# A change to a kernel

A Trainium2 kernel in Tile. Each change is traced through the code before it is run; then its result is given, and at the end why.

## The inputs

From the reference program:

~~~python
D_MODEL = 1024
BATCH = 1
SEQ = 512
DEPTH = 2
CHUNK = 64
QBLK = 128
POOL_WINDOWS = (2, 4, 8, 16)
POOL_GROUP = D_MODEL // 8
POOL_WIDTH = POOL_GROUP * len(POOL_WINDOWS)
DSA_HEADS = 8
DSA_HEAD_DIM = D_MODEL // 16
DSA_WIDTH = DSA_HEADS * DSA_HEAD_DIM
KV_RANK = D_MODEL // 8
IDX_HEADS = 4
IDX_DIM = D_MODEL // 16
TOPK_MAX = 256
MIX_WIDTH = POOL_WIDTH + DSA_WIDTH
EVEN_SPLITS = (POOL_WIDTH,
               POOL_WIDTH + DSA_WIDTH,
               POOL_WIDTH + DSA_WIDTH + KV_RANK,
               POOL_WIDTH + DSA_WIDTH + KV_RANK + IDX_HEADS * IDX_DIM,
               POOL_WIDTH + DSA_WIDTH + KV_RANK + IDX_HEADS * IDX_DIM + IDX_DIM)
EVEN_IN = EVEN_SPLITS[-1] + IDX_HEADS
GDN_HEADS = 8
GDN_HEAD_DIM = D_MODEL // GDN_HEADS
GDN_WIDTH = GDN_HEADS * GDN_HEAD_DIM
SHORT_CONV = 4
ODD_SPLITS = (3 * GDN_WIDTH, 4 * GDN_WIDTH, 4 * GDN_WIDTH + GDN_HEADS)
ODD_IN = 4 * GDN_WIDTH + 2 * GDN_HEADS
D_FF = (8 * D_MODEL // 3) // 128 * 128
FFN_CONV = 3
~~~

The reference program's inputs, by name, type and shape:

~~~text
x: float32 [1, 512, 1024]
c: float32 [1, 1024]
e_mod_w: float32 [1, 1024, 3072]
e_mod_b: float32 [1, 3072]
e_w_in: float32 [1, 1024, 1476]
e_pool_w: float32 [1, 4, 128, 128]
e_pool_scale: float32 [1, 512]
e_kv_norm: float32 [1, 128]
e_w_uk: float32 [1, 8, 128, 64]
e_w_uv: float32 [1, 8, 128, 64]
e_w_out: float32 [1, 1024, 1024]
e_ln_g: float32 [1, 1024]
e_ln_b: float32 [1, 1024]
o_mod_w: float32 [1, 1024, 3072]
o_mod_b: float32 [1, 3072]
o_w_in: float32 [1, 1024, 4112]
o_conv_w: float32 [1, 4, 3072]
o_a_log: float32 [1, 8]
o_dt_bias: float32 [1, 8]
o_out_norm: float32 [1, 128]
o_w_out: float32 [1, 1024, 1024]
o_ln_g: float32 [1, 1024]
o_ln_b: float32 [1, 1024]
f_mod_w: float32 [2, 1024, 3072]
f_mod_b: float32 [2, 3072]
f_w_up: float32 [2, 1024, 5376]
f_conv_w: float32 [2, 3, 5376]
f_conv_b: float32 [2, 5376]
f_w_down: float32 [2, 2688, 1024]
f_ln_g: float32 [2, 1024]
f_ln_b: float32 [2, 1024]
~~~

## The kernel

This version passes the check below.

~~~python
import math
from contextlib import ExitStack
import concourse.bass as bass
import concourse.tile as tile
from concourse import bass_utils, mybir
from concourse.masks import make_identity, make_lower_triangular, make_upper_triangular
from concourse._compat import with_exitstack
F32 = mybir.dt.float32
F32R = mybir.dt.float32r
AF = mybir.ActivationFunctionType
ALU = mybir.AluOpType
P = 128
S = 512
D = 1024
NB = S // P
KC = D // P
DFF = 2688
NF = DFF // P
ALPHA = 4.0 ** 0.25
LN_EPS = 1e-5
RMS_EPS = 1e-6
class Trunk:
    def __init__(self, ctx, tc, a, out, subs):
        self.tc, self.nc, self.a, self.out, self.subs = tc, tc.nc, a, out, subs
        pool = lambda name, **k: ctx.enter_context(tc.tile_pool(name=name, **k))
        self.const = pool("const", bufs=1)
        self.sm = pool("small", bufs=2)
        self.big = pool("big", bufs=1)
        self.psum = pool("psum", bufs=5, space=bass.MemoryType.PSUM)
        self.dram = pool("scratch", bufs=1, space=bass.MemoryType.DRAM)
        self.uid = 0
        self.gens = []
    def nm(self, s):
        self.uid += 1
        return f"{s}_{self.uid}"
    def go(self, gen, rate=1):
        self.gens.append((gen, rate))
    def pump(self, n=1):
        for _ in range(n):
            for item in list(self.gens):
                for _ in range(item[1]):
                    if next(item[0], self) is self:
                        self.gens.remove(item)
                        break
    def drain(self):
        while self.gens:
            self.pump()
    BUFS = {"wr": 3, "wh": 5, "wl": 5, "h4": 8, "g4": 14, "t": 4, "c": 5, "sub": 1, "x": 4, "xn": 2, "gate": 1, "mr": 1, "acc": 1}
    def b(self, tag, shape, dt=F32):
        return self.big.tile(shape, dt, tag=tag, name=self.nm(tag), bufs=self.BUFS[tag])
    def s(self, shape, tag, dt=F32, bufs=2):
        return self.sm.tile(shape, dt, tag=tag, name=self.nm(tag), bufs=bufs)
    def ps(self, tag="chain"):
        return self.psum.tile([P, 512], F32, tag=tag, name=self.nm(tag), bufs={"main": 5, "chain": 3}[tag])
    def split(self, src, shape, htag, ltag, lo_eng=None):
        nc = self.nc
        hi, lo = self.b(htag, shape, F32R), self.b(ltag, shape, F32R)
        nc.scalar.activation(hi, src, AF.Copy)
        (lo_eng or nc.vector).tensor_tensor(lo, src, hi.bitcast(F32), op=ALU.subtract)
        return hi, lo
    def mm3(self, ps, l, r, start, stop):
        mm = self.nc.tensor.matmul
        mm(ps, l[0], r[0], start=start, stop=False)
        mm(ps, l[0], r[1], start=False, stop=False)
        mm(ps, l[1], r[0], start=False, stop=stop)
    def load_w(self, src, c0, n=P, lo_eng=None):
        raw = self.b("wr", [P, KC, n])
        self.nc.sync.dma_start(raw, src[:, c0:c0 + n].rearrange("(k p) n -> p k n", p=P))
        return self.split(raw, [P, KC, n], "wh", "wl", lo_eng)
    def load_rows(self, src, r0):
        raw = self.b("wr", [P, D])
        self.nc.sync.dma_start(raw, src[r0:r0 + P, :])
        return self.split(raw, [P, D], "wh", "wl")
    def proj(self, ps, w, h, cols=slice(0, S), ks=range(KC)):
        for k in ks:
            self.mm3(ps[:, cols], [t[:, k, :] for t in w], [t[k // 2][:, k % 2, cols] for t in h], k == 0, k == KC - 1)
    def projs(self, src, tiles, h, start=None, lo_eng=None):
        nc = self.nc
        first = 4 if start is None else 5
        ws, pss = [], []
        if start is None:
            for t in tiles[:first]:
                ws.append(self.load_w(src, *t))
                pss.append(self.ps("main"))
            for half in (slice(0, S // 2), slice(S // 2, S)):
                for t, w, p in zip(tiles, ws, pss):
                    self.proj(p[:t[1]], w, h, half)
        else:
            done = [0] * first
            for b in range(4):
                next(start)
                for t in tiles[len(ws):min(first, len(ws) + 2)]:
                    ws.append(self.load_w(src, *t, nc.gpsimd))
                    pss.append(self.ps("main"))
                for n, (t, w, p) in enumerate(zip(tiles, ws, pss)):
                    self.proj(p[:t[1]], w, h, ks=range(done[n], 2 * b + 2))
                    done[n] = 2 * b + 2
        AHEAD = 2
        ahead = [self.load_w(src, *t, lo_eng) for t in tiles[first:first + AHEAD]]
        for t, p in zip(tiles, pss):
            yield p[:t[1]]
        for n in range(first, len(tiles)):
            m = tiles[n][1]
            p = self.ps("main")
            self.proj(p[:m], ahead.pop(0), h)
            if n + AHEAD < len(tiles):
                ahead.append(self.load_w(src, *tiles[n + AHEAD], lo_eng))
            yield p[:m]
    def load_x(self, tb):
        t = self.b("x", [P, D])
        self.nc.sync.dma_start(t, self.a["x"][0, tb * P:(tb + 1) * P, :])
        return t
    def columns(self, parts, name):
        nc = self.nc
        st = self.s([P, P], "stage")
        nc.gpsimd.memset(st, 0.0)
        r = 0
        for ap, n in parts:
            nc.scalar.dma_start(st[r:r + n, :], ap)
            r += n
        p = self.ps()
        nc.tensor.transpose(p[:, :P], st, self.ident)
        o = self.const.tile([P, r], F32, name=name)
        nc.vector.tensor_copy(o[:, :r], p[:, :r])
        return o
    def setup(self):
        nc, a, c = self.nc, self.a, self.const
        self.xs = []
        for tb in range(NB):
            self.xs.append(self.load_x(tb))
        self.ident = c.tile([P, P], F32, name="ident")
        make_identity(nc, self.ident)
        self.junk = c.tile([P, P], F32, name="junk")
        self.ones = c.tile([P, P], F32, name="ones")
        nc.vector.memset(self.ones, 1.0)
        self.mhalf = c.tile([P, 32], F32, name="mhalf")
        nc.vector.memset(self.mhalf, -0.5)
        self.cs = self.columns([(a["c"][0].rearrange("(k p) -> k p", p=P), KC)], "cs")
        nc.scalar.activation(self.cs[:, :KC], self.cs[:, :KC], AF.Silu)
        parts = []
        for i, (kind, l) in enumerate(self.subs):
            parts.append((a[kind + "_mod_b"][l, 0:2 * D].rearrange("(r p) -> r p", p=P), 16))
            parts.append((a[kind + "_ln_g"][l].rearrange("(r p) -> r p", p=P), 8))
            parts.append((a[kind + "_ln_b"][l].rearrange("(r p) -> r p", p=P), 8))
        self.pc = self.columns(parts, "pc")
    def mod_acc(self, i, j):
        nc = self.nc
        kind, l = self.subs[i]
        w = self.a[kind + "_mod_w"][l]
        acc = self.b("acc", [P, D])
        for k in range(KC):
            raw = self.b("mr", [P, D])
            nc.sync.dma_start(raw, w[k * P:(k + 1) * P, j * D:(j + 1) * D])
            if self.mod_off_dve:
                r = acc if k == 0 else raw
                nc.scalar.activation(r, raw, AF.Copy, scale=self.cs[:, k:k + 1])
                if k:
                    nc.gpsimd.tensor_tensor(acc, acc, r, op=ALU.add)
            elif k == 0:
                nc.vector.tensor_scalar(acc, raw, self.cs[:, 0:1], None, op0=ALU.mult)
            else:
                nc.vector.scalar_tensor_tensor(acc, raw, self.cs[:, k:k + 1], acc, op0=ALU.mult, op1=ALU.add)
            yield
        return acc
    def mod_cols(self, i, j):
        nc = self.nc
        acc = yield from self.mod_acc(i, j)
        o = self.s([P, KC], f"modc{j}")
        for q in range(2):
            self.sum_rows(acc[:, q * 512:(q + 1) * 512], o[:, 4 * q:4 * q + 4])
            yield
        nc.vector.tensor_tensor(o, o, self.pc[:, 32 * i + 8 * j:32 * i + 8 * j + 8], op=ALU.add)
        return o
    def sum_rows(self, acc, out):
        n = out.shape[1]
        p = self.ps()
        for k in range(n):
            self.nc.tensor.transpose(p[:, k * P:(k + 1) * P], acc[:, k * P:(k + 1) * P], self.ident)
        self.nc.vector.tensor_reduce(out, p[:, :n * P].rearrange("p (k n) -> p k n", n=P), op=ALU.add, axis=mybir.AxisListType.X)
    def mod_gb(self, i):
        nc = self.nc
        sc = yield from self.mod_cols(i, 1)
        sh = yield from self.mod_cols(i, 0)
        G = self.s([P, KC], "G")
        nc.vector.tensor_scalar(G, sc, 1.0, None, op0=ALU.add)
        B = sh
        if i > 0:
            c0 = 32 * (i - 1) + 16
            B = self.s([P, KC], "B")
            nc.vector.tensor_tensor(B, self.pc[:, c0 + 8:c0 + 16], G, op=ALU.mult)
            nc.vector.tensor_tensor(B, B, sh, op=ALU.add)
            nc.vector.tensor_tensor(G, G, self.pc[:, c0:c0 + 8], op=ALU.mult)
        self.GB = (G, B)
    def mod_gate(self, i):
        nc = self.nc
        kind, l = self.subs[i]
        row = self.b("xn", [1, D])
        nc.scalar.dma_start(row, self.a[kind + "_mod_b"][l:l + 1, 2 * D:3 * D])
        acc = yield from self.mod_acc(i, 2)
        nc.gpsimd.tensor_tensor(acc[0:1, :], acc[0:1, :], row, op=ALU.add)
        g = self.b("gate", [P, D])
        for h in range(2):
            p = self.ps()
            nc.tensor.matmul(p, self.ones, acc[:, h * 512:(h + 1) * 512], start=True, stop=True)
            nc.scalar.activation(g[:, h * 512:(h + 1) * 512], p, AF.Copy)
        self.gate = g
    def side(self, i):
        yield from self.mod_gate(i)
        if i + 1 < len(self.subs):
            yield from self.mod_gb(i + 1)
    def new_h(self):
        return ([self.b("h4", [P, 2, S], F32R) for _ in range(4)], [self.b("h4", [P, 2, S], F32R) for _ in range(4)])
    def make_h(self, tb, xn, h):
        nc = self.nc
        G, B = self.GB
        cols = slice(tb * P, (tb + 1) * P)
        for q in range(2):
            p = self.ps()
            t = self.b("c", [P, 4, P])
            for c in range(4):
                k = 4 * q + c
                nc.tensor.transpose(p[:, c * P:(c + 1) * P], xn[:, k * P:(k + 1) * P], self.ident)
                nc.vector.tensor_scalar(t[:, c, :], p[:, c * P:(c + 1) * P], G[:, k:k + 1], B[:, k:k + 1], op0=ALU.mult, op1=ALU.add)
            for j in range(2):
                hi, lo = h[0][2 * q + j][:, :, cols], h[1][2 * q + j][:, :, cols]
                nc.scalar.activation(hi, t[:, 2 * j:2 * j + 2, :], AF.Copy)
                nc.vector.tensor_tensor(lo, t[:, 2 * j:2 * j + 2, :], hi.bitcast(F32), op=ALU.subtract)
    def start(self, h):
        nc = self.nc
        kind, l = self.subs[0]
        w = self.a[kind + "_mod_w"][l]
        for b in range(4):
            col = []
            for j in (1, 0):
                accs = []
                for q in range(2):
                    raw = self.b("g4", [P, 4, 256])
                    c0 = j * D + b * 256
                    nc.sync.dma_start(raw, w[q * 512:(q + 1) * 512, c0:c0 + 256].rearrange("(k p) n -> p k n", p=P))
                    off_dve = (j, q) == (0, 1)
                    if q == 0 or off_dve:
                        acc = self.b("c", [P, 256])
                        accs.append(acc)
                    for k in range(4):
                        c = self.cs[:, 4 * q + k:4 * q + k + 1]
                        first = k == 0 and (q == 0 or off_dve)
                        if off_dve:
                            r = acc if first else self.b("c", [P, 256])
                            nc.scalar.activation(r, raw[:, k, :], AF.Copy, scale=c)
                            if not first:
                                nc.gpsimd.tensor_tensor(acc, acc, r, op=ALU.add)
                        elif first:
                            nc.vector.tensor_scalar(acc, raw[:, k, :], c, None, op0=ALU.mult)
                        else:
                            nc.vector.scalar_tensor_tensor(acc, raw[:, k, :], c, acc, op0=ALU.mult, op1=ALU.add)
                for other in accs[:-1]:
                    nc.vector.tensor_tensor(acc, acc, other, op=ALU.add)
                o = self.s([P, 2], f"sc{j}")
                self.sum_rows(acc, o)
                nc.vector.scalar_tensor_tensor(o, o, float(j), self.pc[:, 8 * j + 2 * b:8 * j + 2 * b + 2], op0=ALU.add, op1=ALU.add)
                col.append(o)
            for k in range(2):
                p = self.ps()
                for tb in range(NB):
                    nc.tensor.transpose(p[:, tb * P:(tb + 1) * P], self.xs[tb][:, (2 * b + k) * P:(2 * b + k + 1) * P], self.ident)
                t = self.b("t", [P, S])
                nc.scalar.activation(t, p, AF.Identity, scale=col[0][:, k:k + 1], bias=col[1][:, k:k + 1])
                hi, lo = h[0][b][:, k, :], h[1][b][:, k, :]
                nc.scalar.activation(hi, t, AF.Copy)
                nc.vector.tensor_tensor(lo, t, hi.bitcast(F32), op=ALU.subtract)
            yield
    def epilogue(self, i, tb, pair, h):
        nc = self.nc
        x = self.xs[tb]
        if tb == 0:
            kind, l = self.subs[i]
            self.lng, self.lnb = self.b("acc", [P, D]), self.b("mr", [P, D])
            nc.sync.dma_start(self.lng, self.a[kind + "_ln_g"][l:l + 1, :].partition_broadcast(P))
            nc.sync.dma_start(self.lnb, self.a[kind + "_ln_b"][l:l + 1, :].partition_broadcast(P))
        st = self.s([P, 2, 6], "st")
        for q in range(2):
            c = slice(q * 512, (q + 1) * 512)
            t = self.b("c", [P, 512])
            nc.vector.tensor_tensor(t, pair[q], self.gate[:, c], op=ALU.mult)
            nc.vector.scalar_tensor_tensor(x[:, c], x[:, c], ALPHA, t, op0=ALU.mult, op1=ALU.add)
            nc.vector.bn_stats(st[:, q, :], x[:, c])
        mv = self.s([P, 2], "mv")
        nc.vector.bn_aggr(mv, st)
        r = self.s([P, 1], "rstd")
        nc.vector.tensor_scalar(r, mv[:, 1:2], LN_EPS, None, op0=ALU.add)
        nc.gpsimd.tensor_tensor(r, r, self.mhalf[:, 0:1], op=ALU.pow)
        xn = self.b("xn", [P, D])
        nc.vector.tensor_scalar(xn, x, mv[:, 0:1], r, op0=ALU.subtract, op1=ALU.mult)
        if h is not None:
            self.make_h(tb, xn, h)
        nc.gpsimd.tensor_tensor(x, xn, self.lng, op=ALU.mult)
        nc.gpsimd.tensor_tensor(x, x, self.lnb, op=ALU.add)
        if h is None:
            nc.sync.dma_start(self.out[0, tb * P:(tb + 1) * P, :], x)
    def ffn(self, i, l, h):
        nc, a = self.nc, self.a
        cw = self.columns([(a["f_conv_w"][l].rearrange("k (n p) -> (k n) p", p=P), 3 * 2 * NF)], f"cw{i}")
        cb = self.columns([(a["f_conv_b"][l].rearrange("(n p) -> n p", p=P), 2 * NF)], f"cb{i}")
        self.go(self.side(i), 2)
        gs = [self.b("g4", [P, 2, S]) for _ in range((NF + 1) // 2)]
        av = []
        tiles = [(n * P, P) for f in range(NF) for n in (f, NF + f)]
        for (c0, _), p in zip(tiles, self.projs(a["f_w_up"][l], tiles, h, self.begin)):
            n = c0 // P
            t = self.b("t", [P, S])
            nc.scalar.activation(t, p, AF.Identity, bias=cb[:, n:n + 1], scale=cw[:, 4 * NF + n:4 * NF + n + 1])
            for k in (1, 2):
                nc.vector.scalar_tensor_tensor(t[:, k:], p[:, :S - k], cw[:, 2 * NF * (2 - k) + n:2 * NF * (2 - k) + n + 1],
                                               t[:, k:], op0=ALU.mult, op1=ALU.add)
            av.append(t)
            if len(av) == 2:
                f = n - NF
                nc.scalar.activation(av[0], av[0], AF.Silu)
                nc.vector.tensor_tensor(gs[f // 2][:, f % 2, :], av[0], av[1], op=ALU.mult)
                av = []
                self.pump()
        self.drain()
        hn = self.new_h() if i + 1 < len(self.subs) else None
        pss = [[self.ps("chain" if 2 * tb + q < 3 else "main") for q in range(2)] for tb in range(NB)]
        LAST = 3
        def mms(tb, f, w, g):
            for q in range(2):
                self.mm3(pss[tb][q], [t[:, f % 2, tb * P:(tb + 1) * P] for t in g],
                         [t[:, q * 512:(q + 1) * 512] for t in w], f == 0, f == NF - 1)
        late = []
        for j in range(len(gs)):
            n = min(2, NF - 2 * j)
            tag = ("wh", "wl") if j == 0 else ("h4", "h4") if j < len(gs) - 3 else ("g4", "g4")
            g = self.split(gs[j][:, :n, :], [P, n, S], *tag)
            for f in range(2 * j, 2 * j + n):
                w = self.load_rows(a["f_w_down"][l], f * P)
                if f < NF - LAST:
                    for tb in range(NB):
                        mms(tb, f, w, g)
                else:
                    late.append((f, w, g))
        for tb in range(NB):
            for f, w, g in late:
                mms(tb, f, w, g)
            self.epilogue(i, tb, pss[tb], hn)
        return hn
    def run(self):
        self.setup()
        h = self.new_h()
        for i, (kind, l) in enumerate(self.subs):
            self.begin = self.start(h) if i == 0 else None
            self.mod_off_dve = kind == "e"
            h = {"e": self.even, "o": self.odd, "f": self.ffn}[kind](i, l, h)
    def out_proj(self, i, wsrc, lhs):
        kept = self.BUFS["wh"]
        pss = {}
        def mms(tb, f, w, start, stop):
            for q in range(2):
                self.mm3(pss[tb][q], lhs(tb, f), [t[:, q * 512:(q + 1) * 512] for t in w], start, stop)
        w = [self.load_rows(wsrc, f * P) for f in range(2)]
        for tb in (0, 1):
            pss[tb] = [self.ps("main") for _ in range(2)]
        for f in range(KC):
            for tb in (0, 1):
                mms(tb, f, w[f], f == 0, f == KC - 1)
            if f + 2 < KC:
                w.append(self.load_rows(wsrc, (f + 2) * P))
            yield
        hn = self.hn = self.new_h() if i + 1 < len(self.subs) else None
        for tb in (0, 1):
            self.epilogue(i, tb, pss[tb], hn)
        res = range(KC - kept, KC)
        for tb in (2, 3):
            pss[tb] = [self.ps("main") for _ in range(2)]
            for f in res:
                mms(tb, f, w[f], f == res[0], False)
        for f in range(KC - kept):
            w[f] = self.load_rows(wsrc, f * P)
        for tb in (2, 3):
            for f in range(KC - kept):
                mms(tb, f, w[f], False, f == KC - kept - 1)
            self.epilogue(i, tb, pss[tb], hn)
    def even(self, i, l, h):
        nc, a = self.nc, self.a
        mm, tr = nc.tensor.matmul, nc.tensor.transpose
        NEG = -1e30
        PAD = 16
        kvn = self.s([P, P], "kvn", bufs=1)
        nc.scalar.dma_start(kvn, a["e_kv_norm"][l:l + 1, :].partition_broadcast(P))
        psc = self.columns([(a["e_pool_scale"][l].rearrange("(g p) -> g p", p=P), 4)], "psc")
        inv = self.s([P, 16], "inv", bufs=1)
        for t in range(15):
            nc.gpsimd.memset(inv[:, t:t + 1], 1.0 / (t + 1))
        mb0 = self.s([P, P], "mb0", bufs=1)
        nc.gpsimd.memset(mb0, 0.0)
        nc.gpsimd.memset(mb0[:64, 64:], NEG)
        tiles = [(1152, P), (1280, P), (1408, 68), (1024, P)] + [(512 + j * P, P) for j in range(4)] + [(j * P, P) for j in (3, 2, 1, 0)]
        out = self.projs(a["e_w_in"][l], tiles, h, self.begin, nc.gpsimd)
        qi = self.b("g4", [P, 2, S])
        for j in range(2):
            nc.scalar.activation(qi[:, j, :], next(out), AF.Copy)
        p = next(out)
        ki = self.b("t", [P, S])
        nc.scalar.activation(ki[:64], p[:64], AF.Copy)
        nc.scalar.dma_start(ki[64:], ki[:64])
        wr = self.b("t", [P, S])
        nc.scalar.activation(wr[64:68, :], p[64:68], AF.Copy, scale=1.0 / 16)
        wi = self.s([P, 16], "wi", bufs=1)
        mb12 = self.b("g4", [P, 5, P])
        mb = [mb0, mb12[:, :2, :].rearrange("p c n -> p (c n)"), mb12[:, 2:, :].rearrange("p c n -> p (c n)"), self.b("c", [P, S])]
        def topk():
            for tb in range(1, NB):
                acc = mb[tb]
                for r in range(16):
                    m8 = self.s([P, 8], "m8")
                    nc.vector.max(m8, acc)
                    nc.vector.match_replace(acc, m8, acc, -3e38)
                    if r % 8 == 7:
                        yield
                nc.vector.tensor_scalar(acc, acc, -2e38, NEG, op0=ALU.is_gt, op1=ALU.mult)
        def scores():
            p = self.ps()
            for tb in range(NB):
                tr(p[:, 4 * tb:4 * tb + 4], wr[64:68, tb * P:(tb + 1) * P], self.ident[64:68, 64:68])
            nc.vector.tensor_copy(wi, p[:, :16])
            for tb in range(1, NB):
                n = (tb + 1) * P
                acc = mb[tb]
                for ih in (0, 2, 1, 3):
                    b0 = (ih % 2) * 64
                    p = self.ps("main")
                    mm(p[:, :n], qi[b0:b0 + 64, ih // 2, tb * P:(tb + 1) * P], ki[b0:b0 + 64, :n], start=True, stop=True)
                    r = self.b("c", [P, S])
                    nc.scalar.activation(r[:, :n], p[:, :n], AF.Relu)
                    s = wi[:, 4 * tb + ih:4 * tb + ih + 1]
                    if ih == 0:
                        nc.vector.tensor_scalar(acc, r[:, :n], s, None, op0=ALU.mult)
                    else:
                        nc.vector.scalar_tensor_tensor(acc, r[:, :n], s, acc, op0=ALU.mult, op1=ALU.add)
                nc.vector.memset(acc[:64, n - 64:n], NEG)
                if tb == 1:
                    self.go(topk())
                yield
        ck = self.b("g4", [P, 2, S])
        ckn, cknT = ck[:, 0, :].rearrange("p (j r) -> p j r", r=P), ck[:, 1, :]
        ct = self.b("t", [P, S])
        nc.scalar.activation(ct, next(out), AF.Copy)
        def latent():
            p = self.ps()
            ss = self.s([P, NB], "ss")
            for tb in range(NB):
                c = slice(tb * P, (tb + 1) * P)
                tr(p[:, c], ct[:, c], self.ident)
                nc.scalar.activation(self.junk, p[:, c], AF.Square, accum_out=ss[:, tb:tb + 1])
            nc.vector.tensor_scalar(ss, ss, 1.0 / P, RMS_EPS, op0=ALU.mult, op1=ALU.add)
            nc.gpsimd.tensor_tensor(ss, ss, self.mhalf[:, :NB], op=ALU.pow)
            for tb in range(NB):
                nc.vector.scalar_tensor_tensor(ckn[:, tb, :], p[:, tb * P:(tb + 1) * P], ss[:, tb:tb + 1], kvn, op0=ALU.mult, op1=ALU.mult)
            yield
            p = self.ps()
            for tb in range(NB):
                tr(p[:, tb * P:(tb + 1) * P], ckn[:, tb, :], self.ident)
            nc.scalar.activation(cknT, p, AF.Copy)
        qT = [self.b("g4", [P, 2, S]) for _ in range(2)]
        wv = self.b("g4", [P, 8, 64])
        wt = self.b("xn", [P, 2, 4, P])
        wkT, wp = wt[:, 0], wt[:, 1]
        nc.sync.dma_start(wp, a["e_pool_w"][l].rearrange("g c d -> c g d"))
        wk = self.b("xn", [P, 8, 64])
        nc.sync.dma_start(wk, a["e_w_uk"][l].rearrange("h r d -> r h d"))
        nc.sync.dma_start(wv, a["e_w_uv"][l].rearrange("h r d -> r h d"))
        def uk():
            p = self.ps()
            for j in range(4):
                tr(p[:, j * P:(j + 1) * P], wk[:, 2 * j:2 * j + 2, :], self.ident)
            nc.scalar.activation(wkT, p.rearrange("p (j r) -> p j r", r=P), AF.Copy)
            yield
        self.go(scores())
        self.go(latent())
        self.go(uk())
        self.go(self.side(i), 2)
        for j in range(4):
            nc.scalar.activation(qT[j // 2][:, j % 2, :], next(out), AF.Copy)
            self.pump()
        ql = [self.b("x", [P, 2, S]) for _ in range(4)]
        def qlat(j):
            for e in range(2):
                p = self.ps()
                mm(p, wkT[64 * e:64 * e + 64, j, :], qT[j // 2][64 * e:64 * e + 64, j % 2, :], start=True, stop=True)
                nc.scalar.activation(ql[j][:, e, :], p, AF.Copy)
            yield
        yh = [self.b("g4", [P, 2, S], F32R) for _ in range(4)]
        yl = [self.b("g4", [P, 2, S], F32R) for _ in range(4)]
        def attend(tb, j, gap):
            n = (tb + 1) * P
            cols = slice(tb * P, n)
            lgs = self.b("h4", [P, 2, n])
            for e in range(2):
                p = self.ps("main")
                mm(p[:, :n], ql[j][:, e, cols], cknT[:, :n], start=True, stop=True)
                lg = lgs[:, e, :]
                mx = self.s([P, 2], "mx", bufs=12)
                nc.vector.tensor_tensor_reduce(lg, p[:, :n], mb[tb], 1.0, -3e38, op0=ALU.add, op1=ALU.max, accum_out=mx[:, 0:1])
                nc.vector.tensor_scalar(mx[:, 0:1], mx[:, 0:1], -0.125, None, op0=ALU.mult)
                nc.scalar.activation(lg, lg, AF.Exp, bias=mx[:, 0:1], scale=0.125, accum_out=mx[:, 1:2])
                nc.vector.reciprocal(mx[:, 1:2], mx[:, 1:2])
                nc.gpsimd.tensor_scalar(lg, lg, mx[:, 1:2], 1.0, op0=ALU.mult, op1=ALU.mult)
            for _ in range(gap):
                yield
            pT = self.b("h4", [P, tb + 1, 2, P])
            for e in range(2):
                p = self.ps()
                for c in range(tb + 1):
                    tr(p[:, c * P:(c + 1) * P], lgs[:, e, c * P:(c + 1) * P], self.ident)
                nc.scalar.activation(pT[:, :, e, :], p[:, :n].rearrange("p (c t) -> p c t", t=P), AF.Copy)
            yield
            p = self.ps()
            for c in range(tb + 1):
                mm(p[:, :2 * P], ckn[:, c, :], pT[:, c, :, :], start=c == 0, stop=c == tb)
            oT = self.b("c", [P, 2, P])
            nc.scalar.activation(oT, p[:, :2 * P], AF.Copy)
            yield
            p = self.ps()
            for e in range(2):
                mm(p[64 * e:64 * e + 64, :P], wv[:, 2 * j + e, :], oT[:, e, :], start=True, stop=True)
            hi, lo = yh[2 + j // 2][:, j % 2, cols], yl[2 + j // 2][:, j % 2, cols]
            nc.scalar.activation(hi, p[:, :P], AF.Copy)
            nc.vector.tensor_tensor(lo, p[:, :P], hi.bitcast(F32), op=ALU.subtract)
        def pooled(gi, p):
            u = self.b("g4", [P, PAD + S])
            nc.gpsimd.memset(u[:, :PAD], 0.0)
            nc.scalar.activation(u[:, PAD:], p, AF.Copy)
            src = u
            for st in range(gi + 1):
                lag = 1 << st
                dst = self.b("g4", [P, PAD + S])
                nc.gpsimd.memset(dst[:, :lag], 0.0)
                nc.gpsimd.tensor_tensor(dst[:, lag:], src[:, lag:], src[:, :PAD + S - lag], op=ALU.add)
                src = dst
            w = 2 << gi
            m = self.b("t", [P, S])
            nc.vector.scalar_tensor_tensor(m, src[:, PAD:], 1.0 / w, u[:, PAD:], op0=ALU.mult, op1=ALU.subtract)
            nc.vector.tensor_tensor(m[:, :w - 1], src[:, PAD:PAD + w - 1], inv[:, :w - 1], op=ALU.mult)
            nc.vector.tensor_tensor(m[:, :w - 1], m[:, :w - 1], u[:, PAD:PAD + w - 1], op=ALU.subtract)
            for _ in range(3):
                yield
            p = self.ps()
            mm(p, wp[:, gi, :], m, start=True, stop=True)
            hi, lo = yh[gi // 2][:, gi % 2, :], yl[gi // 2][:, gi % 2, :]
            nc.scalar.activation(hi, p, AF.Copy, scale=psc[:, gi:gi + 1])
            nc.vector.scalar_tensor_tensor(lo, p, psc[:, gi:gi + 1], hi.bitcast(F32), op0=ALU.mult, op1=ALU.subtract)
        for gi in (3, 2, 1, 0):
            self.go(pooled(gi, next(out)))
            self.pump()
        for j in range(4):
            self.go(qlat(j))
            self.pump()
        for tb in (0, 1):
            for j in range(4):
                self.go(attend(tb, j, 3))
                self.pump()
        first = self.out_proj(i, a["e_w_out"][l], lambda tb, f: [t[f // 2][:, f % 2, tb * P:(tb + 1) * P] for t in (yh, yl)])
        for j in range(4):
            self.go(attend(2, j, 2))
            self.pump()
        for j in range(4):
            self.go(attend(3, j, 1))
            self.pump()
            next(first)
            next(first)
        self.drain()
        self.xs = [self.load_x(tb) for tb in range(NB)]
        for _ in first:
            pass
        return self.hn
    def odd(self, i, l, h):
        nc, a = self.nc, self.a
        win = a["o_w_in"][l]
        H = 8
        mm, tr = nc.tensor.matmul, nc.tensor.transpose
        def k1(name, n=P):
            return self.s([P, n], name, bufs=1)
        def bc(ap, n):
            return ap.unsqueeze(2).to_broadcast([P, ap.shape[1], n])
        def over(ap, m):
            return ap.unsqueeze(1).to_broadcast([P, m, ap.shape[1]])
        up, low, inc, off32 = k1("up"), k1("low"), k1("inc"), k1("off32")
        make_upper_triangular(nc, up, 1.0)
        make_lower_triangular(nc, low, 1.0, diag=False)
        make_lower_triangular(nc, inc, 1.0)
        nc.gpsimd.memset(off32, 0.0)
        for q in (0, 2):
            nc.gpsimd.memset(off32[32 * q + 32:32 * q + 64, 32 * q:32 * q + 32], 1.0)
        cw = self.columns([(a["o_conv_w"][l].rearrange("k (n p) -> (k n) p", p=P), 96)], "ocw")
        onb, dtb, alg = k1("onb"), k1("dtb", H), k1("alg", H)
        nc.scalar.dma_start(onb, a["o_out_norm"][l:l + 1, :].partition_broadcast(P))
        nc.scalar.dma_start(dtb, a["o_dt_bias"][l:l + 1, :].partition_broadcast(P))
        nc.scalar.dma_start(alg, a["o_a_log"][l:l + 1, :].partition_broadcast(P))
        NH = NB * H
        z, e = k1("z", 64), k1("e", 64)
        beta, t1, t2, t3, g = (k1(n, NH) for n in ("beta", "t1", "t2", "t3", "g"))
        ex = k1("ex", 3 * NH)
        eg, er, el = ex[:, :NH], ex[:, NH:2 * NH], ex[:, 2 * NH:]
        ssk, ssq = k1("ssk", NH), k1("ssq", NH)
        rk, c2, br2, rb, fq = (k1(n, NH) for n in ("rk", "c2", "br2", "rb", "fq"))
        hcol = lambda t, hd: t.rearrange("p (t h) -> p t h", h=H)[:, :, hd]
        th = lambda t: t.rearrange("p (t h) -> p t h", h=H)
        v4 = lambda p: p.rearrange("p (t s) -> p t s", s=P)
        pc = lambda t, n: t[:, n * P:(n + 1) * P]
        dram = lambda name, shape: self.dram.tile(shape, F32, name=name)
        dec_d, a_d, x_d = dram("dec_d", [H, P, S]), dram("a_d", [H, NB, P, P]), dram("x_d", [NB, NH, 32, 32])
        vb_d, og_d, kd_d, at_d = (dram(n, [NB, P, D]) for n in ("vb_d", "og_d", "kd_d", "at_d"))
        put = lambda d, hd, t: nc.sync.dma_start(d[:, :, hd * P:(hd + 1) * P].rearrange("t p d -> p t d"), t)
        def scalars(p):
            ba = self.b("c", [16, S])
            nc.scalar.activation(ba, p, AF.Copy)
            p = self.ps()
            for tb in range(NB):
                tr(p[:, 16 * tb:16 * tb + 16], ba[:, tb * P:(tb + 1) * P], self.ident[:16, :16])
            p4 = p[:, :64].rearrange("p (t x h) -> p t x h", x=2, h=H)
            z4 = z.rearrange("p (x t h) -> p t x h", x=2, h=H)
            nc.vector.tensor_copy(z4[:, :, 0, :], p4[:, :, 0, :])
            nc.vector.tensor_tensor(z4[:, :, 1, :], p4[:, :, 1, :], over(dtb, NB), op=ALU.add)
            bz, az, be, ae = z[:, :NH], z[:, NH:], e[:, :NH], e[:, NH:]
            nc.vector.scalar_tensor_tensor(e, z, -1.0, z, op0=ALU.mult, op1=ALU.min)
            nc.scalar.activation(e, e, AF.Exp)
            nc.scalar.activation(alg, alg, AF.Exp)
            nc.vector.tensor_scalar(t1, ae, 2.0, None, op0=ALU.add)
            nc.vector.reciprocal(t1, t1)
            nc.vector.tensor_tensor(t1, t1, ae, op=ALU.mult)
            nc.vector.tensor_tensor(t2, t1, t1, op=ALU.mult)
            nc.vector.tensor_scalar(t3, t2, 1.0 / 17, None, op0=ALU.mult)
            for n in (15, 13, 11, 9, 7, 5, 3):
                nc.vector.scalar_tensor_tensor(t3, t3, 1.0 / n, t2, op0=ALU.add, op1=ALU.mult)
            nc.vector.scalar_tensor_tensor(t3, t3, 1.0, t1, op0=ALU.add, op1=ALU.mult)
            nc.vector.tensor_scalar(az, az, 0.0, None, op0=ALU.max)
            nc.vector.scalar_tensor_tensor(t3, t3, 2.0, az, op0=ALU.mult, op1=ALU.add)
            nc.vector.scalar_tensor_tensor(th(g), th(t3), -1.0, over(alg, NB), op0=ALU.mult, op1=ALU.mult)
            p = self.ps()
            for n, m in enumerate((up, low, self.ones)):
                mm(p[:, NH * n:NH * n + NH], m, g, start=True, stop=True)
            nc.scalar.activation(ex, p[:, :3 * NH], AF.Exp)
            nc.vector.tensor_scalar(t1, bz, 0.0, None, op0=ALU.is_ge)
            nc.vector.tensor_tensor(beta, t1, be, op=ALU.max)
            nc.vector.tensor_scalar(t1, be, 1.0, None, op0=ALU.add)
            nc.vector.reciprocal(t1, t1)
            nc.vector.tensor_tensor(beta, beta, t1, op=ALU.mult)
        def decays():
            for hd in range(H):
                gl = self.b("c", [P, NB, P])
                nc.vector.tensor_tensor(gl, over(low, NB), bc(hcol(g, hd), P), op=ALU.mult)
                yield
                p = self.ps()
                mm(p, up, gl, start=True, stop=True)
                dec = self.b("c", [P, NB, P])
                nc.scalar.activation(dec, v4(p), AF.Exp)
                nc.gpsimd.tensor_tensor(dec, dec, over(inc, NB), op=ALU.mult)
                nc.sync.dma_start(dec_d[hd], dec)
        def conv_silu(c0, p, out):
            n = c0 // P
            t = self.b("t", [P, S])
            nc.scalar.activation(t, p, AF.Identity, scale=cw[:, 72 + n:73 + n])
            for k in (1, 2, 3):
                nc.vector.scalar_tensor_tensor(t[:, k:], p[:, :S - k], cw[:, 24 * (3 - k) + n:24 * (3 - k) + n + 1], t[:, k:], op0=ALU.mult, op1=ALU.add)
            nc.scalar.activation(out, t, AF.Silu)
        def tok_major(src):
            p = self.ps()
            for tb in range(NB):
                tr(pc(p, tb), pc(src, tb), self.ident)
            return p
        def sumsq(p, ss, hd):
            for tb in range(NB):
                nc.scalar.activation(self.junk, pc(p, tb), AF.Square, accum_out=ss[:, tb * H + hd:tb * H + hd + 1])
        kT = [self.b("g4", [P, 2, S]) for _ in range(4)]
        kh = lambda hd: kT[hd // 2][:, hd % 2, :]
        qT = [self.b("g4", [P, 2, S]) for _ in range(4)]
        qh = lambda hd: qT[hd // 2][:, hd % 2, :]
        def k_chain(hd):
            yield
            p = tok_major(kh(hd))
            sumsq(p, ssk, hd)
            rsqrt(rk, ssk, hd)
            kd = self.b("c", [P, NB, P])
            nc.vector.tensor_tensor(kd, v4(p), bc(hcol(er, hd), P), op=ALU.mult)
            put(kd_d, hd, kd)
        def rsqrt(out, ss, hd):
            nc.vector.tensor_scalar(hcol(out, hd), hcol(ss, hd), RMS_EPS, None, op0=ALU.add)
            nc.gpsimd.tensor_tensor(hcol(out, hd), hcol(out, hd), self.mhalf[:, :NB], op=ALU.pow)
        def k_scalars():
            nc.vector.tensor_tensor(rb, rk, beta, op=ALU.mult)
            nc.vector.tensor_tensor(br2, rb, rk, op=ALU.mult)
            nc.vector.scalar_tensor_tensor(c2, br2, -1.0, eg, op0=ALU.mult, op1=ALU.mult)
        def load_dec(hd):
            dec = self.b("c", [P, NB, P])
            nc.sync.dma_start(dec, dec_d[hd])
            return dec
        def v_chain(hd, v):
            yield
            p = tok_major(v)
            vb = self.b("c", [P, NB, P])
            nc.vector.tensor_tensor(vb, v4(p), bc(hcol(rb, hd), P), op=ALU.mult)
            put(vb_d, hd, vb)
        def q_chain(hd):
            dec = load_dec(hd)
            yield
            sumsq(tok_major(qh(hd)), ssq, hd)
            rsqrt(fq, ssq, hd)
            p = self.ps()
            for tb in range(NB):
                mm(pc(p, tb), pc(qh(hd), tb), pc(kh(hd), tb), start=True, stop=True)
            at = self.b("c", [P, NB, P])
            nc.vector.tensor_tensor(at, v4(p), dec, op=ALU.mult)
            yield
            p = self.ps()
            for tb in range(NB):
                tr(pc(p, tb), at[:, tb, :], self.ident)
            atT = self.b("c", [P, NB, P])
            nc.scalar.activation(atT, v4(p), AF.Copy)
            put(at_d, hd, atT)
        def gate_chain(hd, gt):
            yield
            p = tok_major(gt)
            og = self.b("c", [P, NB, P])
            nc.vector.tensor_tensor(og, v4(p), over(onb, NB), op=ALU.mult)
            put(og_d, hd, og)
        def make_a():
            for hd in range(H):
                dec = load_dec(hd)
                p = self.ps()
                A = self.b("c", [P, NB, P])
                for tb in range(NB):
                    mm(pc(p, tb), pc(kh(hd), tb), pc(kh(hd), tb), start=True, stop=True)
                    nc.vector.scalar_tensor_tensor(A[:, tb, :], pc(p, tb), br2[:, tb * H + hd:tb * H + hd + 1], dec[:, tb, :], op0=ALU.mult, op1=ALU.mult)
                nc.sync.dma_start(a_d[hd].rearrange("t c s -> c t s"), A)
                yield
            ad = a_d.rearrange("h t c s -> (h t) c s")
            As = self.b("xn", [P, 32, 32])
            Xs = self.b("xn", [P, 32, 32])
            for q in range(NB):
                r = slice(32 * q, 32 * q + 32)
                nc.sync.dma_start(As[r], ad[:, r, r])
            nc.vector.memset(Xs, 0.0)
            nc.vector.memset(Xs.rearrange("p i j -> p (i j)")[:, ::33], 1.0)
            for j in range(31):
                n, m = 31 - j, j + 1
                t = self.b("sub", [P, 256])
                tv = t[:, :n * m].rearrange("p (i k) -> p i k", k=m)
                nc.vector.tensor_tensor(tv, As[:, j + 1:, j:j + 1].to_broadcast([P, n, m]), Xs[:, j:j + 1, :m].to_broadcast([P, n, m]), op=ALU.mult)
                nc.vector.tensor_tensor(Xs[:, j + 1:, :m], Xs[:, j + 1:, :m], tv, op=ALU.subtract)
                if j % 6 == 5:
                    yield
            nc.sync.dma_start(x_d.rearrange("q b i j -> (q b) i j"), Xs)
        Yt = [self.b("g4", [P, 2, NB, P]) for _ in range(4)]
        Y = lambda hd: Yt[hd // 2][:, hd % 2, :, :]
        def y_chain(hd):
            X, A = self.b("c", [P, NB, P]), self.b("c", [P, NB, P])
            nc.gpsimd.memset(X, 0.0)
            for q in range(NB):
                r = slice(32 * q, 32 * q + 32)
                nc.sync.dma_start(X[r, :, r], x_d[q, hd * NB:(hd + 1) * NB].rearrange("b i j -> i b j"))
            nc.sync.dma_start(A, a_d[hd].rearrange("t c s -> c t s"))
            yield
            B5 = self.b("c", [P, NB, P])
            nc.gpsimd.tensor_tensor(B5, A, over(off32, NB), op=ALU.mult)
            p = self.ps()
            for tb in range(NB):
                tr(pc(p, tb), X[:, tb, :], self.ident)
            y = Y(hd)
            nc.scalar.activation(y, v4(p), AF.Copy)
            yield
            p = self.ps()
            for tb in range(NB):
                mm(pc(p, tb), B5[:, tb, :], y[:, tb, :], start=True, stop=True)
            s1 = self.b("c", [P, NB, P])
            nc.scalar.activation(s1, v4(p), AF.Copy)
            yield
            p = self.ps()
            for tb in range(NB):
                mm(pc(p, tb), X[:, tb, :], s1[:, tb, :], start=True, stop=True)
            nc.vector.tensor_tensor(y, y, v4(p), op=ALU.subtract)
            yield
            p, p2 = self.ps(), self.ps()
            c64 = lambda p, tb: p[:64, tb * 64:(tb + 1) * 64]
            w64 = lambda p: p[:64, :256].rearrange("p (t s) -> p t s", s=64)
            for tb in range(NB):
                tr(c64(p, tb), y[:64, tb, :64], self.ident[:64, :64])
                mm(c64(p2, tb), A[64:, tb, :64], y[64:, tb, 64:], start=True, stop=True)
            x64 = self.b("c", [64, 2, NB, 64])
            nc.scalar.activation(x64[:, 0], w64(p), AF.Copy)
            nc.scalar.activation(x64[:, 1], w64(p2), AF.Copy, scale=-1.0)
            yield
            p = self.ps()
            for tb in range(NB):
                mm(c64(p, tb), x64[:, 0, tb, :], x64[:, 1, tb, :], start=True, stop=True)
            nc.scalar.activation(y[:64, :, 64:], w64(p), AF.Copy)
        cols = [4 * D] + [b + n * P for b in (D, 2 * D, 0, 3 * D) for n in range(H)]
        out = self.projs(win, [(c, 16 if c == 4 * D else P) for c in cols], h, self.begin, nc.gpsimd)
        scalars(next(out))
        self.go(decays())
        self.go(self.side(i))
        for hd in range(H):
            conv_silu(D + hd * P, next(out), kh(hd))
            self.go(k_chain(hd))
            self.pump()
        for hd in range(H):
            v = self.b("t", [P, S])
            conv_silu(2 * D + hd * P, next(out), v)
            self.go(v_chain(hd, v))
            self.pump()
            if hd == 0:
                k_scalars()
                self.go(make_a(), 2)
        for hd in range(H):
            conv_silu(hd * P, next(out), qh(hd))
            self.go(q_chain(hd))
            self.pump()
        for hd in range(H):
            gt = self.b("t", [P, S])
            nc.scalar.activation(gt, next(out), AF.Silu)
            self.go(gate_chain(hd, gt))
            self.go(y_chain(hd), 2)
            self.pump()
            if hd == 1:
                nc.vector.tensor_scalar(fq, fq, P ** -0.5, None, op0=ALU.mult)
        self.drain()
        state = self.b("acc", [P, H, P])
        ys = {}
        def load(d, tag, tb):
            t = self.b(tag, [P, H, P])
            nc.sync.dma_start(t, d[tb].rearrange("p (h d) -> p h d", d=P))
            return t
        def step(tb, grp, vb, kd, at):
            late = tb >= 2
            ps = lambda: self.ps("chain" if late else "main")
            hs = range(4 * grp, 4 * grp + 4)
            gs = slice(4 * grp, 4 * grp + 4)
            cs = slice(tb * P, (tb + 1) * P)
            col = lambda t, hd: t[:, tb * H + hd:tb * H + hd + 1]
            st, R = state[:, gs, :], vb[:, gs, :]
            if tb > 0:
                p = ps()
                for n, hd in enumerate(hs):
                    mm(pc(p, n), kh(hd)[:, cs], st[:, n, :], start=True, stop=True)
                    nc.vector.scalar_tensor_tensor(R[:, n, :], pc(p, n), col(c2, hd), R[:, n, :], op0=ALU.mult, op1=ALU.add)
                p = ps()
                o = self.b("c", [P, 4, P])
                for n, hd in enumerate(hs):
                    mm(pc(p, n), qh(hd)[:, cs], st[:, n, :], start=True, stop=True)
                    nc.scalar.activation(o[:, n, :], pc(p, n), AF.Copy, scale=col(eg, hd))
                yield
            p = ps()
            for n, hd in enumerate(hs):
                mm(pc(p, n), Y(hd)[:, tb, :], R[:, n, :], start=True, stop=True)
            vp = self.b("c", [P, 4, P])
            nc.scalar.activation(vp, v4(p), AF.Copy)
            yield
            if tb < NB - 1:
                p = ps()
                for n, hd in enumerate(hs):
                    mm(pc(p, n), kd[:, hd, :], vp[:, n, :], start=True, stop=True)
                    if tb > 0:
                        nc.vector.scalar_tensor_tensor(st[:, n, :], st[:, n, :], col(el, hd), pc(p, n), op0=ALU.mult, op1=ALU.add)
                if tb == 0:
                    nc.vector.tensor_copy(st, v4(p))
            p = ps()
            for n, hd in enumerate(hs):
                mm(pc(p, n), at[:, hd, :], vp[:, n, :], start=True, stop=True)
            if tb > 0:
                nc.vector.tensor_tensor(R, o, v4(p), op=ALU.add)
            else:
                nc.vector.tensor_copy(R, v4(p))
            yield
        def out_norm(tb, o, og):
            ss = self.s([P, H], "oss")
            for hd in range(H):
                nc.scalar.activation(self.junk, o[:, hd, :], AF.Square, accum_out=ss[:, hd:hd + 1])
            f = fq[:, tb * H:(tb + 1) * H]
            nc.vector.tensor_tensor(ss, ss, f, op=ALU.mult)
            nc.vector.tensor_tensor(ss, ss, f, op=ALU.mult)
            nc.vector.tensor_scalar(ss, ss, 1.0 / P, RMS_EPS, op0=ALU.mult, op1=ALU.add)
            nc.gpsimd.tensor_tensor(ss, ss, self.mhalf[:, :H], op=ALU.pow)
            nc.vector.tensor_tensor(ss, ss, f, op=ALU.mult)
            yield
            for hd in range(H):
                nc.vector.scalar_tensor_tensor(o[:, hd, :], o[:, hd, :], ss[:, hd:hd + 1], og[:, hd, :], op0=ALU.mult, op1=ALU.mult)
            yield
            tag = "g4" if tb % 2 == 0 else "h4"
            yh, yl = self.b(tag, [P, KC, P], F32R), self.b(tag, [P, KC, P], F32R)
            for q in range(2):
                p = self.ps()
                for n in range(4):
                    tr(pc(p, n), o[:, 4 * q + n, :], self.ident)
                hi, lo = yh[:, 4 * q:4 * q + 4, :], yl[:, 4 * q:4 * q + 4, :]
                nc.scalar.activation(hi, v4(p), AF.Copy)
                nc.vector.tensor_tensor(lo, v4(p), hi.bitcast(F32), op=ALU.subtract)
            ys[tb] = (yh, yl)
        first = self.out_proj(i, a["o_w_out"][l], lambda tb, f: [t[:, f, :] for t in ys[tb]])
        ld = lambda tb: [load(d, tag, tb) for d, tag in ((vb_d, "h4"), (kd_d, "h4"), (at_d, "h4"), (og_d, "xn"))]
        nxt = ld(0)
        steps = KC
        for tb in range(NB):
            vb, kd, at, og = nxt
            gens = [step(tb, grp, vb, kd, at) for grp in range(2)]
            if tb < NB - 1:
                nxt = ld(tb + 1)
            for _ in range(3 if tb else 2):
                for gen in gens:
                    next(gen)
                    self.pump()
                    if 1 in ys and steps:
                        steps -= 1
                        next(first)
            self.go(out_norm(tb, vb, og))
        self.drain()
        for _ in first:
            pass
        return self.hn
_INS = ["x", "c", "e_mod_w", "e_mod_b", "e_w_in", "e_pool_w", "e_pool_scale", "e_kv_norm", "e_w_uk", "e_w_uv", "e_w_out",
        "e_ln_g", "e_ln_b", "o_mod_w", "o_mod_b", "o_w_in", "o_conv_w", "o_a_log", "o_dt_bias", "o_out_norm", "o_w_out",
        "o_ln_g", "o_ln_b", "f_mod_w", "f_mod_b", "f_w_up", "f_conv_w", "f_conv_b", "f_w_down", "f_ln_g", "f_ln_b"]
@with_exitstack
def trunk_kernel(ctx: ExitStack, tc: tile.TileContext, a, out, subs=(("e", 0), ("f", 0), ("o", 0), ("f", 1))):
    Trunk(ctx, tc, a, out, subs).run()
def kernel(**inputs):
    import numpy as _np
    import concourse.bacc as _bacc
    from concourse.bass_utils import run_bass_kernel_spmd as _run
    nc = _bacc.Bacc("TRN2", target_bir_lowering=False, num_devices=1)
    arrays, aps = {}, {}
    for name in _INS:
        arr = _np.ascontiguousarray(inputs[name])
        arrays[f"in_{name}_dram"] = arr
        aps[name] = nc.dram_tensor(f"in_{name}_dram", arr.shape, mybir.dt.from_np(arr.dtype), kind="ExternalInput").ap()
    out = nc.dram_tensor("out_0_dram", (1, S, D), F32, kind="ExternalOutput").ap()
    with tile.TileContext(nc) as tc:
        trunk_kernel(tc, aps, out)
    r = _run(nc, [arrays], core_ids=[0])
    return r.results[0]["out_0_dram"]
~~~

## The check

Each version is built for the chip and then run in the instruction-level simulator with its race detector on. The run must end, and the outputs must be finite and agree with the reference within bounds. A version can fail by a data race, a semaphore race, a deadlock, NaN or inf, wrong values, a read of memory that it has not written, or a refusal by the build. The simulator fills memory that was never written with NaN and refuses most reads of bytes that still belong to an earlier tile. Tile gives a tile its slot at its first write; tiles of one tag take their slots in the order in which the code first writes them, while other ready work may be reordered; a deadlock over slots is found when the kernel is built.

## Change 1, to the kernel above

~~~diff
--- before.py
+++ after.py
@@ -51,7 +51,7 @@
     def s(self, shape, tag, dt=F32, bufs=2):
         return self.sm.tile(shape, dt, tag=tag, name=self.nm(tag), bufs=bufs)
     def ps(self, tag="chain"):
-        return self.psum.tile([P, 512], F32, tag=tag, name=self.nm(tag), bufs={"main": 5, "chain": 3}[tag])
+        return self.psum.tile([P, 512], F32, tag=tag, name=self.nm(tag), bufs={"main": 4, "chain": 3, "side": 1}[tag])
     def split(self, src, shape, htag, ltag, lo_eng=None):
         nc = self.nc
         hi, lo = self.b(htag, shape, F32R), self.b(ltag, shape, F32R)
@@ -76,7 +76,7 @@
             self.mm3(ps[:, cols], [t[:, k, :] for t in w], [t[k // 2][:, k % 2, cols] for t in h], k == 0, k == KC - 1)
     def projs(self, src, tiles, h, start=None, lo_eng=None):
         nc = self.nc
-        first = 4 if start is None else 5
+        first = 4
         ws, pss = [], []
         if start is None:
             for t in tiles[:first]:
@@ -171,9 +171,9 @@
             yield
         nc.vector.tensor_tensor(o, o, self.pc[:, 32 * i + 8 * j:32 * i + 8 * j + 8], op=ALU.add)
         return o
-    def sum_rows(self, acc, out):
+    def sum_rows(self, acc, out, tag="side"):
         n = out.shape[1]
-        p = self.ps()
+        p = self.ps(tag)
         for k in range(n):
             self.nc.tensor.transpose(p[:, k * P:(k + 1) * P], acc[:, k * P:(k + 1) * P], self.ident)
         self.nc.vector.tensor_reduce(out, p[:, :n * P].rearrange("p (k n) -> p k n", n=P), op=ALU.add, axis=mybir.AxisListType.X)
@@ -200,7 +200,7 @@
         nc.gpsimd.tensor_tensor(acc[0:1, :], acc[0:1, :], row, op=ALU.add)
         g = self.b("gate", [P, D])
         for h in range(2):
-            p = self.ps()
+            p = self.ps("side")
             nc.tensor.matmul(p, self.ones, acc[:, h * 512:(h + 1) * 512], start=True, stop=True)
             nc.scalar.activation(g[:, h * 512:(h + 1) * 512], p, AF.Copy)
         self.gate = g
@@ -256,7 +256,7 @@
                 for other in accs[:-1]:
                     nc.vector.tensor_tensor(acc, acc, other, op=ALU.add)
                 o = self.s([P, 2], f"sc{j}")
-                self.sum_rows(acc, o)
+                self.sum_rows(acc, o, "chain")
                 nc.vector.scalar_tensor_tensor(o, o, float(j), self.pc[:, 8 * j + 2 * b:8 * j + 2 * b + 2], op0=ALU.add, op1=ALU.add)
                 col.append(o)
             for k in range(2):
@@ -321,7 +321,7 @@
                 self.pump()
         self.drain()
         hn = self.new_h() if i + 1 < len(self.subs) else None
-        pss = [[self.ps("chain" if 2 * tb + q < 3 else "main") for q in range(2)] for tb in range(NB)]
+        pss = [[self.ps(("chain", "side", "main")[max(0, 2 * tb + q - 2) if 2 * tb + q < 4 else 2]) for q in range(2)] for tb in range(NB)]
         LAST = 3
         def mms(tb, f, w, g):
             for q in range(2):
~~~

### Trace

1. The hunks, in order.
 - `ps`: the "main" tag goes from 5 to 4 PSUM tiles, "chain" stays at 3, and a new tag "side" has 1.
 - `projs`: `first` is 4 in both modes; with `start` it was 5.
 - `sum_rows`: takes a tag, default "side".
 - `mod_gate`: its two broadcast matmuls write "side" tiles.
 - `start`: calls `sum_rows` with "chain", as before in effect.
 - `ffn`: the eight accumulators are spread over chain, side and main by a new index expression.

2. PSUM size. Each tile is `[P, 512]` F32, which is 2 KiB per partition, one bank. Tags give 4 + 3 + 1 = 8 banks, and the Trainium skill's PSUM page gives 8 banks per partition. The former split was 5 + 3 = 8. It fits exactly.

3. `first = 4` with `start`. `done = [0] * 4`. At b=0, `tiles[0:min(4, 2)]` loads two weights; at b=1, `tiles[2:4]` loads two more; at b=2 and b=3 the slice is empty. The late two run `ks=range(0, 4)` at b=1, so k=0 carries the start flag. At b=3 every tile reaches `range(6, 8)`, and k=7 stops. Then `ahead` starts at tiles[4], and the later loop starts at n=4. No tile is skipped or done twice. In `even`, tiles[0:4] are two index-query tiles, the 68-row tile and the latent tile, consumed in that order.

4. The 5th "main" tile in `projs`. Tile n=4 is written after `next(out)` has been called a fifth time. By then `qi`, `ki`, `wr` and `ct` have copies out of the first four recorded. Those copies depend on no later "main" tile, so the slots come free. Closed.

5. The "side" tag with one slot. In `mod_gate` each `p` is read by `nc.scalar.activation(g[...], p, AF.Copy)` before the next is allocated. In `sum_rows`, `tensor_reduce` into `out` frees it. These readers wait on `acc`, on `gate` and on the small tags, and `side` runs gate, then column 1, then column 0, strictly in sequence. Only one `side` generator is live per sublayer, and `drain()` ends it. A chain of one works here.

6. The `ffn` index. For n = 2·tb + q: n = 0, 1, 2 gives `max(0, n-2)` = 0, "chain"; n = 3 gives 1, "side"; n = 4 to 7 gives 2, "main". That is 3 + 1 + 4 = 8 tiles, one per bank available. `self.drain()` comes before, so the side generator holds nothing. In the epilogue, `make_h` takes a "chain" tile only after tb 0's two chain accumulators have been read by its `tensor_tensor`. Closed.

7. Is any user of "main" holding four and needing a fifth? `scores` allocates one at a time and each is read by a Relu at once. It ends in the four pumps of the `qT` loop: tb 1, 2, 3, then the finish. So the pooled tiles, whose reader runs at the first pump after `next(out)`, do not compete with it. Closed for `scores`.

8. `attend` and `out_proj` in `even`. `out_proj` allocates, on its first `next`,
 `for tb in (0, 1): pss[tb] = [self.ps("main") for _ in range(2)]`,
 which is four "main" tiles. All four are first written at f=0 by `mms(tb, f, w[f], f == 0, f == KC - 1)`. They are accumulated over f = 0..7, and their only reader is `self.epilogue(i, tb, pss[tb], hn)` after the loop. The last `attend` loop of `even` is
 `self.go(attend(3, j, 1)); self.pump(); next(first); next(first)`.
 - j=0: the pump starts attend(3,0), which writes two "main" tiles one after the other; each is read by `tensor_tensor_reduce`. Then `next(first)` writes the four accumulators. Slots in use: 4 of 4. The second `next` runs f=1.
 - j=1: the pump starts attend(3,1): `p = self.ps("main")`, then `mm(p[:, :n], ...)`. This is a further "main" tile, first written after the four accumulators in code order. No slot is free. With 5 slots one was left for exactly this.
 - j=2 and j=3 ask for the same.

9. Can the scheduler move the release forward? The question is whether the epilogue for tb 0 can run before attend(3,1)'s logits. The remaining `out_proj` matmuls for f = 2..7 read `yh`, `yl` at tb 0 and 1 only and do not need attend(3). The reader of the accumulator, though, is
 `t = self.b("c", [P, 512])`, `nc.vector.tensor_tensor(t, pair[q], self.gate[:, c], op=ALU.mult)`.
 Its output is a tile of tag "c". attend(3,1) has its own "c" tile, `oT = self.b("c", [P, 2, P])`, written in its code before the epilogue, because `self.drain()` precedes the `for _ in first` that runs the epilogue. Tiles of one tag are first written in code order, so `t` cannot be written before `oT` of attend(3,1).

10. What `oT` needs: `nc.scalar.activation(oT, p[:, :2 * P], AF.Copy)` reads a product of `pT`, which is the transpose of `lgs`, which `tensor_tensor_reduce` writes from the "main" tile of attend(3,1). The cycle closes: the logits tile waits for an accumulator slot; the slot waits for the epilogue's `tensor_tensor`; its output `t` waits behind `oT`; `oT` waits for the logits tile. The number of "c" slots (5) does not matter, since order alone blocks it. A second edge points the same way: `self.xs` is reloaded into tag "x", whose four slots hold `ql`, read by every attend(3, j), so the epilogue's later work on `x` also waits.

11. The odd sublayer. `out_proj` is first stepped when `1 in ys`, that is after `out_norm(1)` has finished during tb=2. There `ps = lambda: self.ps("chain" if late else "main")` with `late = tb >= 2` uses "chain", so four held "main" tiles leave nobody waiting. The second half, tb 2 and 3, takes its four after the first epilogues have read theirs. Closed; the fault is confined to `even`, which comes first in `subs`.

12. Weighing. The bank total, the reduced `first`, the one-slot "side" tag and the `ffn` index all hold. The deciding fault is step 8 with steps 9 and 10: four "main" slots are all held by `out_proj` of sublayer 0 while attend(3,1) needs a fifth, and tag order forbids the early release. It rests on no timing and arises on every schedule, and a slot cycle is found when the kernel is built. The forecast is a deadlock at build, before any value is computed.

Verdict before the run: it deadlocks (chance of passing: 3 in 100).

### Result

The version deadlocked.

~~~text
DeadlockException: Deadlock detected!
Tile stage_995_5012 (needed by I-5013, InstMemset from kernel.py::116) is waiting for a slot of tag 'stage' of pool 'small' (bufs=2); all of that tag's slots are held by stage_584_2367, stage_586_2374.
Tile x_518_2047 (needed by I-2048, InstDMACopy from kernel.py::111) is waiting for a slot of tag 'x' of pool 'big' (bufs=4); all of that tag's slots are held by x_209_896, x_210_897, x_211_898, x_517_2045.
Tile main_466_1796 (needed by I-1797, InstMatmult from kernel.py::500) is waiting for a slot of tag 'main' of pool 'psum' (bufs=4); all of that tag's slots are held by main_446_1720, main_447_1721, main_448_1722, main_449_1723.
Tile wh_556_2223 (needed by I-2225, InstActivation from kernel.py::58) is waiting for a slot of tag 'wh' of pool 'big' (bufs=5); all of that tag's slots are held by wh_454_1756, wh_471_1826, wh_474_1844, wh_490_1910, wh_493_1928.
Tile wr_599_2392 (needed by I-2393, InstDMACopy from kernel.py::68) is waiting for a slot of tag 'wr' of pool 'big' (bufs=3); all of that tag's slots are held by wr_555_2221, wr_558_2227, wr_561_2233.
Tile mr_625_2637 (needed by I-2638, InstDMACopy from kernel.py::153) is waiting for a slot of tag 'mr' of pool 'big' (bufs=1); all of that tag's slots are held by mr_530_2062.
If the tiles on a line above must be live at the same time, raise bufs= for their tag or give some of them another tag.
  line 935, in kernel: with tile.TileContext(nc) as tc:
~~~

## Trying a fix

Step 8 found this fault, and steps 9 and 10 close its cycle. In the message, main_446, 447, 448 and 449 are the accumulators of `out_proj`; main_466, needed by the matmul at line 500, is the logits tile of `attend(3, 1)`. Those logits need a slot outside "main".

~~~diff
--- before.py
+++ after.py
@@ -497,5 +497,5 @@
             lgs = self.b("h4", [P, 2, n])
             for e in range(2):
-                p = self.ps("main")
+                p = self.ps("chain" if tb == NB - 1 else "main")
                 mm(p[:, :n], ql[j][:, e, cols], cknT[:, :n], start=True, stop=True)
                 lg = lgs[:, e, :]
~~~

With tb = 3 on "chain", nothing asks for a "main" slot between the first `next(first)` and the epilogues. Every "chain" tile there is read before its generator yields, so three slots suffice and waits point backward in the code. The total stays 4 + 3 + 1 = 8 banks. `odd` already switches tags this way. The main risk is a fault in a later sublayer that the first stop hid; the recount of `ffn` and `odd` found none. Chance of passing: 92 in 100.

The patched version passed the check.

The pass confirms that moving the tb 3 logits to "chain" ends the slot cycle, and it bears out the count for `odd` and `ffn`; the patched version was not run on a chip. The patch cures the fault and keeps change 1 whole. It gives up slot room: those logits now share three "chain" slots with the transposes. `attend(3, 0)` did not need the move, so `tb == NB - 1 and j > 0` would be narrower; no run tested that.

## Why change 1 failed

The rule that decides the case is that tiles of one tag are first written in code order; it comes from the stated check, and the message shows only the full tags. It puts the epilogue's `t` behind `oT`, so the four accumulators cannot be released first. Before change 1 a fifth "main" slot served the logits, one tile at a time. The waits on x, wh, wr, mr and stage come later in the code and are likely consequences.

On a chip. The build stops while the instructions are being ordered, so no program exists and nothing reaches a chip.

The trace in hindsight. The forecast was right. Steps 8 to 10 decided it: four "main" slots held, a fifth asked for, and the "c" order blocking the epilogue. The message confirms the first two; the "c" order is inferred from code and the stated rule.

Step 10 is false in its side edge: "whose four slots hold `ql`, read by every attend(3, j)". Each `attend(3, j)` reads `ql[j]` alone. In the message three slots are held by x_209 to x_211, likely `ql[1]` to `ql[3]`, and the fourth by x_517, likely the reloaded block 0. So the block-0 epilogue likely had its x, and this edge does not block its release of the accumulators. The main cycle stands without it.

The pass of the patched version supports steps 2 to 6 and 11.

To carry over. When a PSUM tag loses a slot, count the accumulators a generator holds across its yields and what code interleaved with it asks of that tag. Then check whether the reader that frees them writes a tile whose tag order puts it behind the waiting work.
